# A change to a kernel

A Trainium2 kernel in raw Bass. Each change is traced through the code before it is run; then its result is given, and at the end why.

## The inputs

From the reference program:

~~~python
D_MODEL = 1024
BATCH = 1
SEQ = 1024
DEPTH = 1
MIX_WIDTH = D_MODEL
CONV_CH = MIX_WIDTH // 2
CONV_GROUPS = 8
CONV_WIDTH = 31
RWKV_HEAD = 64
RWKV_CH = MIX_WIDTH - CONV_CH
RWKV_HEADS = RWKV_CH // RWKV_HEAD
LORA_W = 32
LORA_A = 32
LORA_V = 32
LORA_G = 96
RWKV_IN = 3 * RWKV_CH + LORA_W + LORA_A + LORA_G
IN_COLS = 2 * CONV_CH + RWKV_IN
N_GROUPS = 4
EXPERTS_PER_GROUP = 8
N_EXPERTS = N_GROUPS * EXPERTS_PER_GROUP
TOP_K = 2
EXPERT_FF = 512
MOE_BLOCK = 512
PLE_DIM = 256
NORM_EPS = 1e-6
LN_EPS = 1e-5
GN_EPS = 64e-5
kernel_name = "hymba_conformer_rwkv7_hmoe"
~~~

The reference program's inputs, by name, type and shape:

~~~text
x: float32 [1, 1024, 1024]
p: float32 [1, 1, 1024, 256]
mix_norm: float32 [1, 1024]
w_in: float32 [1, 1024, 2720]
conv_w: float32 [1, 31, 512]
conv_b: float32 [1, 512]
conv_ln_g: float32 [1, 512]
conv_ln_b: float32 [1, 512]
rwkv_mu: float32 [1, 1696]
rwkv_w0: float32 [1, 512]
rwkv_w2: float32 [1, 32, 512]
rwkv_a0: float32 [1, 512]
rwkv_a2: float32 [1, 32, 512]
rwkv_g2: float32 [1, 96, 512]
rwkv_kk: float32 [1, 512]
rwkv_ka: float32 [1, 512]
rwkv_rk: float32 [1, 8, 64]
rwkv_gn_g: float32 [1, 512]
rwkv_gn_b: float32 [1, 512]
rwkv_v0: float32 [0, 512]
rwkv_v1: float32 [0, 512, 32]
rwkv_v2: float32 [0, 32, 512]
w_out: float32 [1, 1024, 1024]
ffn_norm: float32 [1, 1024]
router_group_w: float32 [1, 1024, 4]
router_group_b: float32 [1, 4]
router_expert_w: float32 [1, 4, 1024, 8]
router_expert_b: float32 [1, 4, 8]
expert_w_gate: float32 [1, 32, 1024, 512]
expert_w_up: float32 [1, 32, 1024, 512]
expert_w_down: float32 [1, 32, 512, 1024]
ple_norm: float32 [1, 1024]
ple_gate_w: float32 [1, 1024, 1024]
ple_proj_w: float32 [1, 256, 1024]
final_norm: float32 [1024]
~~~

## The kernel

This version passes the check below. Parts that the changes do not touch are left out, as marked.

~~~python
from contextlib import ExitStack
import numpy as np
import concourse.bass as bass
from concourse import mybir
F32 = mybir.dt.float32
BF16 = mybir.dt.bfloat16
I32 = mybir.dt.int32
U32 = mybir.dt.uint32
ALU = mybir.AluOpType
ACT = mybir.ActivationFunctionType
AX_X = mybir.AxisListType.X
P = 128
T = 1024
# ... lines 14 to 17 left out
PAIRS = 4
HD = 64
C = 64
NCH = T // C
TAPS = 31
G = 4
# ... lines 24 to 33 left out
LEVELS = (2, 4, 8, 16, 32)
# ... lines 35 to 58 left out
    both = lambda m: np.concatenate([m * (hj == 0), m * (hj == 1)], axis=1)
# ... lines 60 to 77 left out
class Chain:
    def __init__(self, eng, sem):
        self.eng, self.sem, self.base, self.n = eng, sem, 0, 0
    def link(self, ins):
        self.n += 1
        ins.then_inc(self.sem, 1)
        self.eng.wait_ge(self.sem, self.base + self.n)
    def enter(self, i, per):
        self.outer, self.per = self.base + self.n, per
        self.base, self.n = self.outer + i * per, 0
    def leave(self, count):
        assert self.n == self.per, (self.n, self.per)
        self.base, self.n = self.outer + count * self.per, 0
def program(nc, t):
    with ExitStack() as ctx:
        def sb(name, shape, dt=F32, where=ctx):
            return where.enter_context(nc.sbuf_tensor(name, shape, dt))
        def sem(name):
            return ctx.enter_context(nc.semaphore(name))
        ps = ctx.enter_context(nc.psum_tensor("ps", [P, 8, HALF], F32))
# ... lines 98 to 108 left out
        reset = sb("reset", [P, T], BF16)
# ... lines 110 to 113 left out
        PCH = sb("PCH", [P, NCH, PAIRS])
        def V(name, i=0, n=1, rows=P):
            return vec[0:rows, VCOL[name] + i:VCOL[name] + i + n]
        def VD(name, i):
            return vec[:, bass.ds(i + VCOL[name], 1)]
        def flat(x):
            return x[:, :, :].rearrange("p a c -> p (a c)")
        def flat2(x):
            return x.rearrange("p a b c -> p (a b c)")
        def twice(x):
            return x.unsqueeze(2).to_broadcast([P, PAIRS, 2, C])
        def over_pairs(m):
            return m.unsqueeze(1).to_broadcast([P, PAIRS, C])
        def over_pairs2(m):
            return m.rearrange("p (a c) -> p a c", a=2).unsqueeze(1).to_broadcast([P, PAIRS, 2, C])
        def K(name, n=None, rows=P):
            w = dict(_ccols)[name]
            return cst[0:rows, CCOL[name]:CCOL[name] + (n or w)]
        arena = sb("arena", [P, ARENA * 256])
        class Region:
            def __init__(self, kib):
                self.at = int(kib * 256)
            def take(self, *shape, rows=P):
                n = int(np.prod(shape))
                x = arena[0:rows, self.at:self.at + n]
                self.at += n
                assert self.at <= ARENA * 256
                if len(shape) == 1:
                    return x
                names = "abcde"[:len(shape)]
                return x.rearrange(f"p ({' '.join(names)}) -> p {' '.join(names)}",
                                   **{q: w for q, w in zip(names[1:], shape[1:])})
        m = Region(0)
        pk = m.take(NCH, PAIRS, 5, C)
        m = Region(80)
        uT = m.take(KT, T)
        wz = [m.take(KT * P) for s in range(3)]
        wa2 = m.take(P, rows=2 * 32)
        zr, zk, zv = (m.take(T + 1) for _ in range(3))
        zval = m.take(T)
        b_ld = m.take(T)
        b_e1 = m.take(T)
        b_c = m.take(T)
        b_a = m.take(T)
        b_rs = m.take(T)
        b_ks = m.take(T)
        b_t = m.take(T)
        b_kk = m.take(T)
        b_sq = m.take(T)
        lora_nrm = m.take(T)
        lora = lora_nrm[0:64, :]
        nrm = lora_nrm[64:66, :]
        wl = lora
        glu = m.take(TAPS - 1 + T)
# ... lines 168 to 187 stand in the diff
        squares = [hb[q] for q in (0, 1, 3, 4)]
        Ybd = m.take(NCH, 2, C)
        g2s = m.take(P, rows=96)
        bonesrk = m.take(P)
        gst = m.take(4, NCH)
        m = Region(0)
# ... lines 194 to 200 left out
        m = Region(160)
# ... lines 202 to 207 left out
        O1, O2, Os, slotm, rank, tbase = (m.take(TT, E) for _ in range(6))
        og, gl1, gl2 = (m.take(TT, G) for _ in range(3))
        esel, e2nd, o1, o2, ew = (m.take(TT, EPG) for _ in range(5))
        gmax, gtop, gsum, gp, m1, m2, etop, dm = (m.take(TT) for _ in range(8))
        cnt, nb, incl, excl = (m.take(E) for _ in range(4))
        ovc = m.take(OVF, E)
        ov = m.take(OVF + 1)
        m = Region(32)
# ... lines 216 to 221 left out
        m = Region(96)
# ... lines 223 to 227 left out
        m = Region(64)
        plew = m.take(KT, D)
        m = Region(96)
        projw = m.take(PLE // P, D)
        yg = [[m.take(D) for k in range(2)] for b in range(2)]
        hs, ns, ob, oq, th2 = ([m.take(D) for b in range(2)] for _ in range(5))
# ... lines 234 to 250 left out
        s_bdz = sem("s_bdz")
        s_bdx = [sem(f"s_bdx{b}") for b in range(2)]
        s_gram = [sem(f"s_gram{b}") for b in range(2)]
        s_turn = [sem(f"s_turn{b}") for b in range(2)]
# ... lines 255 to 260 stand in the diff
        s_ti = [sem(f"s_ti{b}") for b in range(2)]
        s_tt = [sem(f"s_tt{b}") for b in range(2)]
        s_scan = sem("s_scan")
        s_ru = sem("s_ru")
        s_s = sem("s_s"); s_y = sem("s_y")
        s_ti0 = [sem(f"s_ti0{b}") for b in range(2)]
        s_zero = sem("s_zero"); s_zf = sem("s_zf"); s_ycl = sem("s_ycl"); s_wout = sem("s_wout"); s_g2 = sem("s_g2")
# ... lines 268 to 285 left out
        NL = len(LEVELS)
        block = ctx.enter_context(nc.Block())
        @block.sync
        def _(sp):
# ... lines 290 to 299 left out
            with sp.Fori(1, TT // 2) as i:
# ... lines 301 to 306 left out
            with sp.Fori(0, PAIRS - 1) as j:
# ... lines 308 to 318 left out
                sp.dma_start(t["yconv"][j], yc[:, :]).then_inc(s_ycst, 16)
            for s in range(2):
                sp.wait_ge(s_zmm[s], 2 * PAIRS)
                sp.dma_start(wz[s][:, :], t["w_conv"][2 * (PAIRS - 1) + s]).then_inc(s_w[s], 16)
# ... lines 323 to 330 stand in the diff
            with sp.Fori(E, NBLK) as n:
                sp.dma_start(t["ybuf"][bass.ds(n * BLK, BLK), :], zero[:, :]).then_inc(s_zf, 16)
# ... lines 333 to 338 stand in the diff
                sp.wait_ge(s_gmm, p)
                sp.dma_start(g2s[:, :], t["g2"][p]).then_inc(s_g2, 16)
            sp.wait_ge(s_go, PAIRS)
            for b in range(2):
# ... lines 343 to 346 left out
            with sp.Fori(1, TT // 2) as i:
# ... lines 348 to 355 left out
            def block_rows(b, n):
                sp.dma_start(xb[b][:, :], t["xbuf"][bass.ds(n * BLK, BLK), :]).then_inc(s_xb[b], 16)
# ... lines 358 to 366 left out
            with sp.Fori(0, E // 2 - 1) as i:
# ... lines 368 to 376 left out
            with sp.Fori(0, OVF) as n:
                with sp.If(novf > n):
                    e = sp.value_load(ctl[0:1, bass.ds(n, 1)], min_val=0, max_val=E - 1)
# ... lines 380 to 382 left out
                    sp.dma_start(wg[0][:, :, :], t["wg"][bass.ds(e, 1)].rearrange("o (k p) f -> p (o k) f", p=P))\
                        .then_inc(s_wg[0], 16)
                    sp.dma_start(wu[0][:, :, :], t["wu"][bass.ds(e, 1)].rearrange("o (k p) f -> p (o k) f", p=P))\
                        .then_inc(s_wu[0], 16)
                    sp.wait_ge(s_dn, n + E)
                    sp.dma_start(wd[0][:, :, :], t["wd"][bass.ds(e, 1)].rearrange("o (k p) d -> p (o k) d", p=P))\
# ... lines 389 to 398 left out
            with sp.Fori(1, TT // 2) as i:
# ... lines 400 to 405 left out
        def _(pe):
            pe.sem_inc(s_zmm[2], 1)
            pe.wait_ge(s_const, 32)
            ident = K("ident")
            with pe.Fori(0, TT // 2) as i:
                for b in range(2):
                    pe.wait_ge(s_xn, 2 * i + b + 1)
                    pe.wait_ge(s_uT, 2 * i + b + 1)
                    for k in range(KT):
                        last = pe.transpose(ps[:, 2 * b + k // 4, (k % 4) * P:(k % 4 + 1) * P],
                                            xn[b][:, k * P:(k + 1) * P], ident)
# ... lines 417 to 430 left out
            with pe.Fori(0, PAIRS) as j:
# ... lines 432 to 448 left out
                for h in range(2):
                    last = pe.matmul(ps[64:66, 6 + h, :], K("sel2"), b_sq[:, h * HALF:(h + 1) * HALF],
# ... lines 451 to 459 left out
            pe.wait_ge(s_z[1], 2 * PAIRS + 1)
            pe.wait_ge(s_z[0], 2 * PAIRS + 1)
            def bank(b, q, w):
                return ps[:, 3 * b + q, 0:PAIRS * w].rearrange("p (a w) -> p a w", a=PAIRS)
# ... lines 464 to 503 stand in the diff
                        pe.wait_ge(s_ti[b], NL * i + lv + 1)
# ... lines 505 to 548 stand in the diff
            for h2 in range(2):
                for j in range(PAIRS):
                    last = pe.matmul(ps[:, 6 + h2, :], K("ones"), yconv[:, j, h2 * HALF:(h2 + 1) * HALF],
                                     start=(j == 0), stop=(j == PAIRS - 1))
            last.then_inc(s_lnm, 1)
            pe.wait_ge(s_lnc, PAIRS)
            for h2 in range(2):
                for j in range(PAIRS):
                    pe.wait_ge(s_lnsq, j + 1)
                    last = pe.matmul(ps[:, 6 + h2, :], K("ones"), squares[j][:, h2 * HALF:(h2 + 1) * HALF],
                                     start=(j == 0), stop=(j == PAIRS - 1))
            last.then_inc(s_lnq, 1)
            with pe.Fori(0, PAIRS) as p:
# ... lines 562 to 573 left out
                for n in range(NCH):
                    last = pe.matmul(ps[:, n // 8, (n % 8) * C:(n % 8 + 1) * C],
                                     Ybd[:, n, :, :].rearrange("p a c -> p (a c)"), K("istack"), start=True, stop=True)
# ... lines 577 to 581 left out
            with pe.Fori(0, TT // 2) as i:
# ... lines 583 to 591 left out
                for b in range(2):
# ... lines 593 to 595 left out
                    for k in range(KT):
                        last = pe.transpose(ps[:, 4 + k // 4, (k % 4) * P:(k % 4 + 1) * P], u2s[b][:, k * P:(k + 1) * P],
                                            ident)
# ... lines 599 to 605 left out
            pe.matmul(ps[:, 0, 0:TT * E], K("before"), flat(Os), start=True, stop=True)
            pe.matmul(ps[:, 1, 0:TT * E], K("ones"), flat(Os), start=True, stop=True).then_inc(s_cmm, 1)
            def turn_rows(n, b, q):
                pe.wait_ge(s_xb[b], 16 * q + 16)
                pe.wait_ge(s_xts, n + 1)
                for k in range(KT):
                    last = pe.transpose(ps[:, 4 + k // 4, (k % 4) * P:(k % 4 + 1) * P], xb[b][:, k * P:(k + 1) * P], ident)
# ... lines 613 to 664 left out
            def gate_tile(n, b, i):
# ... lines 666 to 672 left out
                for k in range(2):
                    last = pe.transpose(ps[:, 0, k * P:(k + 1) * P], pin[b][:, k * P:(k + 1) * P], ident)
# ... lines 675 to 687 left out
            with pe.Fori(0, TT // 2) as i:
# ... lines 689 to 691 left out
        def _(act):
            act.sem_inc(s_z[2], 1)
            act.sem_inc(s_y, 2)
# ... lines 695 to 697 left out
            with act.Fori(0, TT // 2) as i:
                mine.enter(i, 2)
                for b in range(2):
                    act.wait_ge(s_x[b], 16 * i + 16)
                    col = bass.ds(2 * i + b, 1)
                    mine.link(act.activation(b_e1[:, :], xin[b][:, 0:D], ACT.Square, accum_out=ssq[:, col]))
                    act.activation(std[:, col], ssq[:, col], ACT.Sqrt, scale=1.0 / D, bias=eps_rms[:, :]).then_inc(s_std, 1)
            mine.leave(TT // 2)
            def evac(s, n, out, func, rows=P, **kw):
                act.wait_ge(s_zmm[s], n + 1)
                act.activation(out, ps[0:rows, 2 * s:2 * s + 2, :].rearrange("p a c -> p (a c)"), func,
                               **kw).then_inc(s_z[s], 1)
            evac(0, 0, zr[0:64, 1:T + 1], ACT.Copy, 64)
            evac(1, 0, zk[0:96, 1:T + 1], ACT.Copy, 96)
# ... lines 712 to 716 left out
            with act.Fori(0, PAIRS) as j:
                act.wait_ge(s_dmm, j + 1)
                act.wait_ge(s_pair, j + 1)
                act.activation(b_ld[:, :], low, ACT.Tanh, scale=0.5, bias=w0h[:, bass.ds(j, 1)]).then_inc(s_dth, 1)
                evac(0, 2 * j + 1, zr[:, 1:T + 1], ACT.Copy)
                act.wait_ge(s_amm, j + 1)
                act.activation(b_a[:, :], low, ACT.Tanh, scale=0.5, bias=a0h[:, bass.ds(j, 1)]).then_inc(s_ath, 1)
                evac(1, 2 * j + 1, zk[:, 1:T + 1], ACT.Copy)
                evac(2, j + 1, zv[:, 1:T + 1], ACT.Copy)
# ... lines 726 to 731 left out
                act.activation(b_sq[:, :], b_kk[:, :], ACT.Square).then_inc(s_sq, 1)
                evac(0, 2 * j + 2, zval[:, :], ACT.Copy)
                act.wait_ge(s_ssmm, j + 1)
                act.activation(nrm[:, :], ps[64:66, 6:8, :].rearrange("p a c -> p (a c)"), ACT.Sqrt).then_inc(s_nrm, 1)
# ... lines 736 to 766 stand in the diff
            act.wait_ge(s_lnq, 1)
            act.activation(hb[2][:, :], low, ACT.Sqrt, scale=1.0 / 512, bias=eps_ln[:, :]).then_inc(s_lns, 1)
            lin, tnh = (hb[3], hb[0]), (hb[4], hb[1])
            for j in range(PAIRS):
# ... lines 771 to 773 left out
                act.activation(lin[j % 2][:, :], yconv[:, j, :], ACT.Identity, scale=lngh[:, j:j + 1],
# ... lines 775 to 777 left out
            with act.Fori(0, PAIRS) as p:
# ... lines 779 to 781 left out
                act.activation(gst[:, 2, :], gst[:, 1, :], ACT.Sqrt, scale=1.0 / HD, bias=eps_gn[:, :]).then_inc(s_gsd, 1)
# ... lines 783 to 785 left out
            with act.Fori(0, TT // 2) as i:
                mine.enter(i, 2)
                for b in range(2):
                    n = 2 * i + b
                    act.wait_ge(s_omm, n + 1)
                    tok = bass.ds(256 * i + P * b, P)
                    act.activation(yTs[b][:, 0:PAIRS, :], yconv[:, :, tok], ACT.Copy)
                    act.activation(yTs[b][:, PAIRS:KT, :], yT[:, :, tok], ACT.Copy).then_inc(s_yts, 1)
                for b in range(2):
                    n = 2 * i + b
                    act.wait_ge(s_h, n + 3)
                    mine.link(act.activation(osq[:, :], h[:, bass.ds(n, 1), :].rearrange("p o d -> p (o d)"), ACT.Square,
                                             accum_out=ssq2[:, bass.ds(n, 1)]))
                    act.activation(std2[:, bass.ds(n, 1)], ssq2[:, bass.ds(n, 1)], ACT.Sqrt, scale=1.0 / D,
                                   bias=eps_rms[:, :]).then_inc(s_sd2, 1)
                for b in range(2):
                    act.wait_ge(s_t2, 2 * i + b + 1)
                    act.activation(flat(u2T), ps[:, 4:6, :].rearrange("p a c -> p (a c)"), ACT.Copy).then_inc(s_u2T, 1)
            mine.leave(TT // 2)
            act.wait_ge(s_rte, 1)
            act.activation(flat(gl2), flat(gl2), ACT.Exp).then_inc(s_rta, 1)
# ... lines 807 to 813 left out
            def rows_turned(n):
                act.wait_ge(s_xtm, n + 1)
                act.activation(flat(xTs), ps[:, 4:6, :].rearrange("p a c -> p (a c)"), ACT.Copy).then_inc(s_xts, 1)
# ... lines 817 to 819 left out
            def hidden_turned(n):
                act.wait_ge(s_htm, n + 1)
                act.activation(flat(hTs), ps[:, 6, :], ACT.Copy).then_inc(s_hts, 1)
            def rows_out(n, b, q):
                act.wait_ge(s_dn, n + 1)
                act.wait_ge(s_yst[b], 16 * q + 16)
                act.activation(ys[b][:, :], ps[:, 2:4, :].rearrange("p a c -> p (a c)"), ACT.Copy).then_inc(s_ye, 1)
                act.wait_ge(s_ye, n + 2)
                act.dma_start(t["ybuf"][bass.ds(n * BLK, BLK), :], ys[b][:, :]).then_inc(s_yst[b], 16)
            rows_turned(0)
            hidden_tanh(0)
            with act.Fori(0, E // 2 - 1) as i:
# ... lines 832 to 844 left out
            with act.Fori(0, OVF) as m2:
# ... lines 846 to 858 left out
            def moe_norm(n, b):
                col = bass.ds(n, 1)
# ... lines 861 to 863 left out
            def embedding_turned(n):
                act.wait_ge(s_ptm, n + 1)
                act.activation(flat(pT), ps[:, 0, 0:PLE], ACT.Copy).then_inc(s_pT, 1)
            def gate_and_out(n, b):
                col = bass.ds(n, 1)
# ... lines 869 to 877 left out
            with act.Fori(0, TT // 2 - 1) as i:
                mine.enter(i, 4)
# ... lines 880 to 883 left out
            mine.leave(TT // 2 - 1)
# ... lines 885 to 890 left out
        def _(pool):
            pool.memset(glu[:, 0:TAPS - 1], 0.0).then_inc(s_pool, 1)
            pool.memset(reset[:, :], 1.0).then_inc(s_pool, 1)
            pool.wait_ge(s_pool, 2)
# ... lines 895 to 913 stand in the diff
                            pool.wait_ge(s_xmm[b], NL * i + lv - 1)
# ... lines 915 to 921 stand in the diff
                    pool.wait_ge(s_u2, 2 * i + b + 1)
                    pool.tensor_copy(u2[:, bass.ds(2 * i + b, 1), :].rearrange("p o d -> p (o d)"), u2s[b][:, :])\
                        .then_inc(s_u2c, 1)
            pool.wait_ge(s_slot, 2)
# ... lines 926 to 942 left out
        def _(dve):
# ... lines 944 to 955 left out
            with dve.Fori(0, TT // 2) as i:
                own.enter(i, 2)
                for b in range(2):
                    col = bass.ds(2 * i + b, 1)
# ... lines 960 to 962 left out
                for b in range(2):
                    dve.wait_ge(s_xT, 2 * i + b + 1)
                    for q in range(2):
                        gain = V("mixg", 4 * q, 4).unsqueeze(2).to_broadcast([P, 4, P])
                        last = dve.tensor_tensor(uT[:, 4 * q:4 * q + 4, bass.ds(256 * i + P * b, P)],
                                                 ps[:, 2 * b + q, :].rearrange("p (k c) -> p k c", k=4), gain, ALU.mult)
                    last.then_inc(s_uT, 1)
            own.leave(TT // 2)
# ... lines 971 to 973 left out
            def shift(z, out, mu, rows=P):
                own.link(dve.tensor_tensor(out, z[0:rows, 0:T], z[0:rows, 1:T + 1], ALU.subtract))
                return dve.scalar_tensor_tensor(out=out, in0=out, scalar=mu, in1=z[0:rows, 1:T + 1],
                                                op0=ALU.mult, op1=ALU.add)
            dve.wait_ge(s_z[0], 1)
            shift(zr, lora[:, :], V("mu_wa", rows=64), 64).then_inc(s_lora, 1)
            dve.wait_ge(s_z[1], 1)
            shift(zk, sg_lo[:, :], V("mu_g", rows=96), 96).then_inc(s_glo, 1)
# ... lines 982 to 984 left out
            def chunked(x):
                return x.rearrange("p (n c) -> p n c", c=C)
            with dve.Fori(0, PAIRS) as j:
                own.enter(j, 43)
                def packed(kind):
                    return pk[:, :, bass.ds(j, 1), kind, :].rearrange("p n o c -> p n (o c)")
# ... lines 991 to 1003 left out
                own.link(dve.tensor_tensor(b_t[:, :], zv[:, 0:T], zv[:, 1:T + 1], ALU.subtract))
                own.link(dve.scalar_tensor_tensor(out=packed(4), in0=chunked(b_t[:, :]), scalar=VD("mu_v", j),
                                                  in1=chunked(zv[:, 1:T + 1]), op0=ALU.mult, op1=ALU.add))
# ... lines 1007 to 1012 left out
                dve.tensor_copy(PCH[:, :, bass.ds(j, 1)], chunked(b_e1[:, :])[:, :, C - 1:C])
# ... lines 1014 to 1026 left out
                own.link(dve.scalar_tensor_tensor(out=glu[:, TAPS - 1:TAPS - 1 + T], in0=b_sq[:, :], scalar=1.0,
                                                  in1=zval[:, :], op0=ALU.add, op1=ALU.mult))
                dve.wait_ge(s_ycst, 16 * j + 16)
                def tap(s):
                    return convwh[:, bass.ds(j * TAPS + s, 1)]
                own.link(dve.tensor_scalar(yc[:, :], glu[:, 0:T], tap(0), VD("convb", j), ALU.mult, ALU.add))
                for s in range(1, TAPS):
                    ins = dve.scalar_tensor_tensor(out=yc[:, :], in0=glu[:, s:s + T], scalar=tap(s), in1=yc[:, :],
                                                   op0=ALU.mult, op1=ALU.add)
                    if s < TAPS - 1:
                        own.link(ins)
                ins.then_inc(s_yc, 1)
            own.leave(PAIRS)
# ... lines 1040 to 1082 stand in the diff
            own.link(dve.memset(Ybd[:, :, :, :], 0.0))
            low = ps[:, 6:8, :].rearrange("p a c -> p (a c)")
            dve.wait_ge(s_lnm, 1)
            for j in range(PAIRS):
                dve.scalar_tensor_tensor(out=yconv[:, j, :], in0=low, scalar=-1.0 / 512, in1=yconv[:, j, :],
# ... lines 1088 to 1092 left out
            for j in range(PAIRS):
                dve.tensor_tensor(yconv[:, j, :], yconv[:, j, :], hb[2][:, :], ALU.mult).then_inc(s_lnn, 1)
            lin, tnh = (hb[3], hb[0]), (hb[4], hb[1])
            for j in range(PAIRS):
                dve.wait_ge(s_lnt, 2 * j + 2)
                dve.scalar_tensor_tensor(out=yconv[:, j, :], in0=tnh[j % 2][:, :], scalar=1.0, in1=lin[j % 2][:, :],
# ... lines 1099 to 1102 left out
            with dve.Fori(0, PAIRS) as p:
                own.enter(p, 6)
                yv = Yall[:, :, bass.ds(p, 1), :].rearrange("p n o c -> p n (o c)")
                one = lambda kind: pk[:, :, bass.ds(p, 1), kind, :].rearrange("p n o c -> p n (o c)")
                wide = lambda x: x.unsqueeze(2).to_broadcast([x.shape[0], NCH, HD])
                own.link(dve.tensor_reduce(gst[:, 0, :], yv, AX_X, ALU.add))
                own.link(dve.tensor_scalar(gst[:, 0, :], gst[:, 0, :], -1.0 / HD, None, ALU.mult))
                dve.tensor_tensor(chunked(Yc[:, :]), yv, wide(gst[:, 0, :]), ALU.add).then_inc(s_gc, 1)
                dve.tensor_scalar(bonesrk[:, :], K("bones"), VD("rk", p), None, ALU.mult)
# ... lines 1112 to 1117 left out
                for h2 in range(2):
                    rows = slice(64 * h2, 64 * h2 + 64)
                    last = dve.tensor_tensor(Ybd[rows, :, h2, :], chunked(Yc[rows, :]), wide(gst[rows, 3, :]), ALU.mult)
# ... lines 1121 to 1127 left out
                dve.tensor_tensor(yT[:, bass.ds(p, 1), :].rearrange("p o d -> p (o d)"), b1[:, :], banks(4), ALU.mult)\
                    .then_inc(s_go, 1)
            own.leave(PAIRS)
# ... lines 1131 to 1133 left out
            with dve.Fori(0, TT // 2) as i:
                own.enter(i, 2)
                for b in range(2):
# ... lines 1137 to 1139 left out
                    dve.tensor_tensor(h[:, bass.ds(n, 1), :].rearrange("p o d -> p (o d)"), banks(2 * b), xo[b][:, :],
                                      ALU.add).then_inc(s_h, 1)
                for b in range(2):
                    n = 2 * i + b
                    dve.wait_ge(s_sd2, n + 1)
                    own.link(dve.reciprocal(rstd2[:, bass.ds(n, 1)], std2[:, bass.ds(n, 1)]))
# ... lines 1146 to 1169 left out
            four = lambda x: x.rearrange("p t (g e) -> p t g e", g=G)
# ... lines 1171 to 1181 left out
            dve.tensor_tensor(flat(Os), flat(O1), flat(O2), ALU.add).then_inc(s_rte, 1)
# ... lines 1183 to 1289 left out
def kernel(**inputs):
# ... lines 1291 to 1332 left out
    t["yconv"] = nc.dram_tensor("dr_yconv", (PAIRS, P, T), F32, kind="Internal").ap()
# ... lines 1334 to 1338 left out
~~~

## The check

Each version is built for the chip and then run in the instruction-level simulator with its race detector on. The run must end, and the outputs must be finite and agree with the reference within bounds. A version can fail by a data race, a semaphore race, a deadlock, NaN or inf, wrong values, a read of memory that it has not written, or a refusal by the build. The simulator fills memory that was never written with NaN and refuses most reads of bytes that still belong to an earlier tile.

## Change 1, to the kernel above

~~~diff
--- before.py
+++ after.py
@@ -168,20 +168,24 @@
         yc = m.take(T)
         xin = [zr, zk]
         xn = [zv, zval]
+        Yall = pk[:, :, :, 0, :]
         m = Region(80)
-        Yall = m.take(NCH, PAIRS, HD)
-        yconv = m.take(PAIRS, T)
-        bdx = [m.take(PAIRS * 5, 2, C) for b in range(2)]
-        ktb = [[m.take(PAIRS, P) for b in range(2)] for q in range(2)]
-        vtk = [m.take(PAIRS, HD) for b in range(2)]
-        aak, arb, ark = ([m.take(PAIRS, 2, C) for b in range(2)] for _ in range(3))
+        four = lambda *shape: [[m.take(*shape) for b in range(2)] for u in range(2)]
+        bdar = four(PAIRS * 2, 2, C)
+        bdbkv = [m.take(PAIRS * 3, 2, C) for b in range(2)]
+        btk, ktk = four(PAIRS, P), four(PAIRS, P)
+        vtk = four(PAIRS, HD)
+        aak, arb, ark = four(PAIRS, 2, C), four(PAIRS, 2, C), four(PAIRS, 2, C)
+        TiT2 = four(PAIRS, 2, C)
         LT = [m.take(PAIRS, C) for b in range(2)]
         Loff = [[m.take(PAIRS, 2, C) for q in range(2)] for b in range(2)]
-        Ti2, TiT2, X2 = ([m.take(PAIRS, 2, C) for b in range(2)] for _ in range(3))
+        Ti, Xc = ([m.take(PAIRS, C) for b in range(2)] for _ in range(2))
+        X2 = [m.take(PAIRS, 2, C) for b in range(2)]
         R, U, S0, S1, Stmp = (m.take(PAIRS, HD) for _ in range(5))
         S = [S0, S1]
         zero = m.take(D)
-        m = Region(112)
+        m = Region(96)
+        yconv = m.take(PAIRS, T)
         yT = m.take(PAIRS, T)
         wout = m.take(KT, D)
         hb = [m.take(T) for _ in range(5)]
@@ -255,6 +259,7 @@
         s_msk = [sem(f"s_msk{b}") for b in range(2)]
         s_tok = [sem(f"s_tok{b}") for b in range(2)]
         s_loff = [sem(f"s_loff{b}") for b in range(2)]
+        s_xc = [sem(f"s_xc{b}") for b in range(2)]
         s_xmm = [sem(f"s_xmm{b}") for b in range(2)]
         s_x2 = [sem(f"s_x2{b}") for b in range(2)]
         s_tmm = [sem(f"s_tmm{b}") for b in range(2)]
@@ -323,8 +328,6 @@
             sp.wait_ge(s_yc, PAIRS)
             sp.dma_start(t["yconv"][PAIRS - 1], yc[:, :]).then_inc(s_ycst, 16)
             sp.wait_ge(s_ycst, 16 * (PAIRS + 1))
-            for j in range(PAIRS):
-                sp.dma_start(yconv[:, j, :], t["yconv"][j]).then_inc(s_ycl, 16)
             sp.wait_ge(s_zero, 1)
             with sp.Fori(0, NBLK) as n:
                 sp.dma_start(t["xbuf"][bass.ds(n * BLK, BLK), :], zero[:, :]).then_inc(s_zf, 16)
@@ -333,6 +336,8 @@
             sp.wait_ge(s_zf, 16 * ZEROS)
             sp.wait_ge(s_y, NCH + 2)
             sp.wait_ge(s_s, NCH + 1)
+            for j in range(PAIRS):
+                sp.dma_start(yconv[:, j, :], t["yconv"][j]).then_inc(s_ycl, 16)
             sp.dma_start(g2s[:, :], t["g2"][0]).then_inc(s_g2, 16)
             sp.dma_start(wout[:, :, :], t["w_out"].rearrange("(k p) d -> p k d", p=P)).then_inc(s_wout, 16)
             with sp.Fori(1, PAIRS) as p:
@@ -464,40 +469,69 @@
             scan6 = ps[:, 6, 0:PAIRS * HD].rearrange("p (a w) -> p a w", a=PAIRS)
             scan6u = ps[:, 6, 256:512].rearrange("p (a w) -> p a w", a=PAIRS)
             scan7 = ps[:, 7, 0:PAIRS * HD].rearrange("p (a w) -> p a w", a=PAIRS)
-            def bd(b, p, kind):
-                return bdx[b][:, 5 * p + kind, :, :].rearrange("p a c -> p (a c)")
             def two(x, p):
                 return x[:, p, :, :].rearrange("p a c -> p (a c)")
-            pe.wait_ge(s_s, 1)
-            with pe.Fori(0, NCH // 2) as i:
-                for b in range(2):
-                    c = 2 * i + b
-                    ar = [pk[:, bass.ds(c, 1), p, 0:2, :].rearrange("p o a c -> p (o a c)") for p in range(PAIRS)]
+            def scan_r(i, u, b):
+                c = 2 * i + b
+                pe.wait_ge(s_tt[b], NL * i + NL)
+                pe.wait_ge(s_y, c + 2)
+                pe.wait_ge(s_s, c + 1)
+                for p in range(PAIRS):
+                    pe.matmul(scan6[:, p, :], two(bdar[u][b], 2 * p), S[b][:, p, :], start=True, stop=False)
+                    last = pe.matmul(scan6[:, p, :], two(aak[u][b], p), vtk[u][b][:, p, :], start=False, stop=True)
+                last.then_inc(s_scan, 1)
+            def scan_u(i, u, b):
+                pe.wait_ge(s_ru, 4 * i + 2 * b + 1)
+                for p in range(PAIRS):
+                    last = pe.matmul(scan6u[:, p, :], two(TiT2[u][b], p), R[:, p, :], start=True, stop=True)
+                last.then_inc(s_scan, 1)
+            def scan_sy(i, u, b):
+                pe.wait_ge(s_ru, 4 * i + 2 * b + 2)
+                for p in range(PAIRS):
+                    pe.matmul(scan7[:, p, :], btk[u][b][:, p, :], U[:, p, :], start=True, stop=False)
+                    last = pe.matmul(scan7[:, p, :], ktk[u][b][:, p, :], vtk[u][b][:, p, :], start=False, stop=True)
+                last.then_inc(s_scan, 1)
+                for p in range(PAIRS):
+                    pe.matmul(scan6[:, p, :], two(bdar[u][b], 2 * p + 1), S[b][:, p, :], start=True, stop=False)
+                    pe.matmul(scan6[:, p, :], two(arb[u][b], p), U[:, p, :], start=False, stop=False)
+                    last = pe.matmul(scan6[:, p, :], two(ark[u][b], p), vtk[u][b][:, p, :], start=False, stop=True)
+                last.then_inc(s_scan, 1)
+            def prepare(i, u, scan):
+                def step(f, b):
+                    if scan:
+                        f(i - 1, 1 - u, b)
+                for b in range(2):
+                    ar = [pk[:, bass.ds(2 * i + b, 1), p, 0:2, :].rearrange("p o a c -> p (o a c)") for p in range(PAIRS)]
                     pe.wait_ge(s_bdx[b], i + 1)
                     for p in range(PAIRS):
-                        last = pe.matmul(bank(b, 0, P)[:, p, :], bd(b, p, 2), ar[p], start=True, stop=True)
+                        last = pe.matmul(bank(b, 0, P)[:, p, :], two(bdbkv[b], 3 * p), ar[p], start=True, stop=True)
                     last.then_inc(s_gram[b], 1)
                     for p in range(PAIRS):
-                        last = pe.matmul(bank(b, 1, P)[:, p, :], bd(b, p, 3), ar[p], start=True, stop=True)
+                        last = pe.matmul(bank(b, 1, P)[:, p, :], two(bdbkv[b], 3 * p + 1), ar[p], start=True, stop=True)
                     last.then_inc(s_gram[b], 1)
+                    if scan:
+                        pe.wait_ge(s_tt[b], NL * i)
                     for p in range(PAIRS):
-                        last = pe.transpose(bank(b, 2, P)[:, p, :], bd(b, p, 2), ident)
+                        last = pe.transpose(bank(b, 2, P)[:, p, :], two(bdbkv[b], 3 * p), ident)
                     last.then_inc(s_turn[b], 1)
+                step(scan_r, 0)
                 for b in range(2):
                     pe.wait_ge(s_msk[b], 3 * i + 2)
                     for p in range(PAIRS):
-                        last = pe.transpose(bank(b, 0, P)[:, p, :], bd(b, p, 3), ident)
+                        last = pe.transpose(bank(b, 0, P)[:, p, :], two(bdbkv[b], 3 * p + 1), ident)
                     last.then_inc(s_turn[b], 1)
                     pe.wait_ge(s_msk[b], 3 * i + 3)
                     for p in range(PAIRS):
-                        last = pe.matmul(bank(b, 1, HD)[:, p, :], bd(b, p, 4), K("istack"), start=True, stop=True)
+                        last = pe.matmul(bank(b, 1, HD)[:, p, :], two(bdbkv[b], 3 * p + 2), K("istack"),
+                                         start=True, stop=True)
                     last.then_inc(s_turn[b], 1)
                 for b in range(2):
                     pe.wait_ge(s_tok[b], 3 * i + 1)
                     pe.wait_ge(s_ti0[b], i + 1)
                     for p in range(PAIRS):
-                        last = pe.transpose(bank(b, 2, P)[:, p, :], two(TiT2[b], p), ident)
+                        last = pe.matmul(bank(b, 2, C)[:, p, :], two(TiT2[u][b], p), K("istack"), start=True, stop=True)
                     last.then_inc(s_tmm[b], 1)
+                step(scan_u, 0)
                 for lv in range(NL):
                     for b in range(2):
                         pe.wait_ge(s_loff[b], NL * i + lv + 1)
@@ -505,44 +539,36 @@
                         if lv == 0:
                             pe.wait_ge(s_tok[b], 3 * i + 3)
                         for p in range(PAIRS):
-                            last = pe.matmul(bank(b, 0, P)[:, p, :], two(Loff[b][lv % 2], p), two(Ti2[b], p),
+                            last = pe.matmul(bank(b, 0, C)[:, p, :], two(Loff[b][lv % 2], p), Ti[b][:, p, :],
                                              start=True, stop=True)
                         last.then_inc(s_xmm[b], 1)
+                    if lv < 3:
+                        step((scan_sy, scan_r, scan_sy)[lv], (0, 1, 1)[lv])
                     for b in range(2):
                         if lv > 0:
                             pe.wait_ge(s_tt[b], NL * i + lv)
-                        pe.wait_ge(s_x2[b], NL * i + lv + 1)
                         if lv < NL - 1:
+                            pe.wait_ge(s_xc[b], (NL - 1) * i + lv + 1)
                             for p in range(PAIRS):
-                                last = pe.matmul(bank(b, 1, P)[:, p, :], two(TiT2[b], p), two(X2[b], p),
+                                last = pe.matmul(bank(b, 1, C)[:, p, :], two(TiT2[u][b], p), Xc[b][:, p, :],
                                                  start=True, stop=True)
                             last.then_inc(s_tmm[b], 1)
+                        pe.wait_ge(s_x2[b], NL * i + lv + 1)
                         for p in range(PAIRS):
-                            last = pe.matmul(bank(b, 2, P)[:, p, :], two(X2[b], p), two(TiT2[b], p),
+                            last = pe.matmul(bank(b, 2, P)[:, p, :], two(X2[b], p), two(TiT2[u][b], p),
                                              start=True, stop=True)
                         last.then_inc(s_tmm[b], 1)
-                for b in range(2):
-                    pe.wait_ge(s_tt[b], NL * i + NL)
-                    pe.wait_ge(s_y, 2 * i + b + 2)
-                    pe.wait_ge(s_s, 2 * i + b + 1)
-                    for p in range(PAIRS):
-                        pe.matmul(scan6[:, p, :], bd(b, p, 0), S[b][:, p, :], start=True, stop=False)
-                        last = pe.matmul(scan6[:, p, :], two(aak[b], p), vtk[b][:, p, :], start=False, stop=True)
-                    last.then_inc(s_scan, 1)
-                    pe.wait_ge(s_ru, 4 * i + 2 * b + 1)
-                    for p in range(PAIRS):
-                        last = pe.matmul(scan6u[:, p, :], two(TiT2[b], p), R[:, p, :], start=True, stop=True)
-                    last.then_inc(s_scan, 1)
-                    pe.wait_ge(s_ru, 4 * i + 2 * b + 2)
-                    for p in range(PAIRS):
-                        pe.matmul(scan7[:, p, :], ktb[0][b][:, p, :], U[:, p, :], start=True, stop=False)
-                        last = pe.matmul(scan7[:, p, :], ktb[1][b][:, p, :], vtk[b][:, p, :], start=False, stop=True)
-                    last.then_inc(s_scan, 1)
-                    for p in range(PAIRS):
-                        pe.matmul(scan6[:, p, :], bd(b, p, 1), S[b][:, p, :], start=True, stop=False)
-                        pe.matmul(scan6[:, p, :], two(arb[b], p), U[:, p, :], start=False, stop=False)
-                        last = pe.matmul(scan6[:, p, :], two(ark[b], p), vtk[b][:, p, :], start=False, stop=True)
-                    last.then_inc(s_scan, 1)
+                    if lv == 1:
+                        step(scan_u, 1)
+            pe.wait_ge(s_s, 1)
+            prepare(0, 0, False)
+            with pe.Fori(0, NCH // 4 - 1) as i:
+                prepare(2 * i + 1, 1, True)
+                prepare(2 * i + 2, 0, True)
+            prepare(NCH // 2 - 1, 1, True)
+            for b in range(2):
+                for f in (scan_r, scan_u, scan_sy):
+                    f(NCH // 2 - 1, 1, b)
             pe.wait_ge(s_y, NCH + 2)
             pe.wait_ge(s_s, NCH + 1)
             pe.wait_ge(s_ycl, 16 * PAIRS)
@@ -736,31 +762,52 @@
                 evac(1, 2 * j + 2, b_sq[:, :], ACT.Tanh, scale=0.5)
             def bank(b, q, w):
                 return ps[:, 3 * b + q, 0:PAIRS * w]
-            act.wait_ge(s_bdz, 2)
-            with act.Fori(0, NCH // 2) as i:
-                for b in range(2):
-                    act.wait_ge(s_y, 2 * i + b + 1)
+            def block_diagonal(i, u):
+                for b in range(2):
                     for hd in range(2):
                         rows = slice(64 * hd, 64 * hd + 64)
-                        src = pk[rows, bass.ds(2 * i + b, 1), :, :, :].rearrange("p o a k c -> p (o a k) c")
-                        last = act.activation(bdx[b][rows, :, hd, :], src, ACT.Copy)
+                        for out, kinds in ((bdar[u][b], slice(0, 2)), (bdbkv[b], slice(2, 5))):
+                            src = pk[rows, bass.ds(2 * i + b, 1), :, kinds, :].rearrange("p o a k c -> p (o a) k c")
+                            out = out.rearrange("p (a k) h c -> p a k h c", a=PAIRS)
+                            last = act.activation(out[rows, :, :, hd, :], src, ACT.Copy)
                     last.then_inc(s_bdx[b], 1)
+            def y_out(i, b):
+                act.wait_ge(s_scan, 8 * i + 4 * b + 4)
+                act.activation(Yall[:, bass.ds(2 * i + b, 1), :, :].rearrange("p o a c -> p (o a) c"),
+                               ps[:, 6, 0:PAIRS * HD].rearrange("p (a c) -> p a c", a=PAIRS), ACT.Copy).then_inc(s_y, 1)
+            def prepare(i, u, scan, more):
                 for b in range(2):
                     act.wait_ge(s_turn[b], 3 * i + 1)
-                    act.activation(flat(ktb[0][b]), bank(b, 2, P), ACT.Copy).then_inc(s_tok[b], 1)
+                    act.activation(flat(btk[u][b]), bank(b, 2, P), ACT.Copy).then_inc(s_tok[b], 1)
                 for b in range(2):
                     act.wait_ge(s_turn[b], 3 * i + 2)
-                    act.activation(flat(ktb[1][b]), bank(b, 0, P), ACT.Copy).then_inc(s_tok[b], 1)
+                    act.activation(flat(ktk[u][b]), bank(b, 0, P), ACT.Copy).then_inc(s_tok[b], 1)
                     act.wait_ge(s_turn[b], 3 * i + 3)
-                    act.activation(flat(vtk[b]), bank(b, 1, HD), ACT.Copy).then_inc(s_tok[b], 1)
+                    act.activation(flat(vtk[u][b]), bank(b, 1, HD), ACT.Copy).then_inc(s_tok[b], 1)
                 for lv in range(NL):
                     for b in range(2):
                         act.wait_ge(s_xmm[b], NL * i + lv + 1)
-                        act.activation(flat2(X2[b]), bank(b, 0, P), ACT.Copy).then_inc(s_x2[b], 1)
-                for b in range(2):
-                    act.wait_ge(s_scan, 8 * i + 4 * b + 4)
-                    act.activation(Yall[:, bass.ds(2 * i + b, 1), :, :].rearrange("p o a c -> p (o a c)"),
-                                   ps[:, 6, 0:PAIRS * HD], ACT.Copy).then_inc(s_y, 1)
+                        if lv < NL - 1:
+                            act.activation(flat(Xc[b]), bank(b, 0, C), ACT.Copy).then_inc(s_xc[b], 1)
+                        for hd in range(2):
+                            rows = slice(64 * hd, 64 * hd + 64)
+                            last = act.activation(X2[b][rows, :, hd, :],
+                                                  ps[rows, 3 * b, 0:PAIRS * C].rearrange("p (a c) -> p a c", a=PAIRS),
+                                                  ACT.Copy)
+                        last.then_inc(s_x2[b], 1)
+                    if scan and lv in (1, 3):
+                        y_out(i - 1, (lv - 1) // 2)
+                    if more and lv == 3:
+                        block_diagonal(i + 1, 1 - u)
+            act.wait_ge(s_bdz, 8)
+            block_diagonal(0, 0)
+            prepare(0, 0, False, True)
+            with act.Fori(0, NCH // 4 - 1) as i:
+                prepare(2 * i + 1, 1, True, True)
+                prepare(2 * i + 2, 0, True, True)
+            prepare(NCH // 2 - 1, 1, True, False)
+            for b in range(2):
+                y_out(NCH // 2 - 1, b)
             for j in range(PAIRS):
                 act.wait_ge(s_lnc, j + 1)
                 act.activation(squares[j][:, :], yconv[:, j, :], ACT.Square).then_inc(s_lnsq, 1)
@@ -895,19 +942,18 @@
             pool.memset(reset[:, :].rearrange("p (n c) -> p n c", c=C)[:, :, 0:1], 0.0).then_inc(s_pool, 1)
             pool.wait_ge(s_pair, PAIRS + 1)
             pool.wait_ge(s_ycst, 16 * (PAIRS + 1))
-            for b in range(2):
-                pool.memset(bdx[b][:, :, :, :], 0.0).then_inc(s_bdz, 1)
+            for x in bdar[0] + bdar[1] + bdbkv + X2:
+                pool.memset(x, 0.0).then_inc(s_bdz, 1)
             pool.memset(zero[:, :], 0.0).then_inc(s_zero, 1)
             pool.memset(S[0][:, :, :], 0.0).then_inc(s_s, 1)
-            pool.wait_ge(s_bdz, 2)
+            pool.wait_ge(s_bdz, 8)
             own = Chain(pool, s_pool)
             own.n = 3
-            with pool.Fori(0, NCH // 2) as i:
-                own.enter(i, 2)
+            def prepare(i, u):
                 for b in range(2):
                     pool.wait_ge(s_msk[b], 3 * i + 1)
-                    own.link(pool.tensor_tensor(TiT2[b], twice(LT[b][:, :, :]), over_pairs2(K("first2")), ALU.mult))
-                    pool.tensor_tensor(TiT2[b], TiT2[b], over_pairs2(K("ident")), ALU.add).then_inc(s_ti0[b], 1)
+                    own.link(pool.tensor_tensor(TiT2[u][b], twice(LT[b][:, :, :]), over_pairs2(K("first2")), ALU.mult))
+                    pool.tensor_tensor(TiT2[u][b], TiT2[u][b], over_pairs2(K("ident")), ALU.add).then_inc(s_ti0[b], 1)
                 for lv in range(NL):
                     for b in range(2):
                         if lv >= 2:
@@ -915,7 +961,11 @@
                         mask = cst[:, CCOL["levels2"] + lv * P:CCOL["levels2"] + (lv + 1) * P]
                         pool.tensor_tensor(Loff[b][lv % 2][:, :, :, :], twice(LT[b][:, :, :]), over_pairs2(mask),
                                            ALU.mult).then_inc(s_loff[b], 1)
-            own.leave(NCH // 2)
+            with pool.Fori(0, NCH // 4) as i:
+                own.enter(i, 4)
+                prepare(2 * i, 0)
+                prepare(2 * i + 1, 1)
+            own.leave(NCH // 4)
             pool.sem_inc(s_u2c, 2)
             with pool.Fori(0, TT // 2) as i:
                 for b in range(2):
@@ -1040,43 +1090,61 @@
             dve.wait_ge(s_ycst, 16 * (PAIRS + 1))
             def bank(b, q, w):
                 return ps[:, 3 * b + q, 0:PAIRS * w].rearrange("p (a w) -> p a w", a=PAIRS)
-            with dve.Fori(0, NCH // 2) as i:
-                own.enter(i, 2)
+            def scan_r(i, b):
+                dve.wait_ge(s_scan, 8 * i + 4 * b + 1)
+                dve.tensor_copy(flat(R), ps[:, 6, 0:256]).then_inc(s_ru, 1)
+            def scan_u(i, b):
+                dve.wait_ge(s_scan, 8 * i + 4 * b + 2)
+                dve.tensor_copy(flat(U), ps[:, 6, 256:512]).then_inc(s_ru, 1)
+            def scan_s(i, b):
+                dve.wait_ge(s_scan, 8 * i + 4 * b + 3)
+                own.link(dve.tensor_tensor(flat(Stmp), ps[:, 7, 0:256], flat(S[b]), ALU.add))
+                decay = PCH[:, bass.ds(2 * i + b, 1), :].rearrange("p o a -> p (o a)").unsqueeze(2)\
+                    .to_broadcast([P, PAIRS, HD])
+                dve.tensor_tensor(S[1 - b][:, :, :], Stmp[:, :, :], decay, ALU.mult).then_inc(s_s, 1)
+            def prepare(i, u, scan):
+                def step(f, b):
+                    if scan:
+                        f(i - 1, b)
                 for b in range(2):
                     dve.wait_ge(s_gram[b], 2 * i + 1)
                     g1, g2 = bank(b, 0, P), bank(b, 1, P)
                     dve.tensor_tensor(LT[b][:, :, :], g1[:, :, 0:C], over_pairs(K("strict")), ALU.mult)\
                         .then_inc(s_msk[b], 1)
-                    dve.tensor_tensor(arb[b][:, :, :, :], twice(g1[:, :, C:P]), over_pairs2(K("incl2")), ALU.mult)\
+                    dve.tensor_tensor(arb[u][b], twice(g1[:, :, C:P]), over_pairs2(K("incl2")), ALU.mult)\
                         .then_inc(s_msk[b], 1)
                     dve.wait_ge(s_gram[b], 2 * i + 2)
-                    dve.tensor_tensor(aak[b][:, :, :, :], twice(g2[:, :, 0:C]), over_pairs2(K("strict2")), ALU.mult)
-                    dve.tensor_tensor(ark[b][:, :, :, :], twice(g2[:, :, C:P]), over_pairs2(K("incl2")), ALU.mult)\
+                    dve.tensor_tensor(aak[u][b], twice(g2[:, :, 0:C]), over_pairs2(K("strict2")), ALU.mult)
+                    dve.tensor_tensor(ark[u][b], twice(g2[:, :, C:P]), over_pairs2(K("incl2")), ALU.mult)\
                         .then_inc(s_msk[b], 1)
+                step(scan_r, 0)
                 for b in range(2):
                     dve.wait_ge(s_tmm[b], 2 * NL * i + 1)
-                    dve.tensor_copy(flat2(Ti2[b]), ps[:, 3 * b + 2, :]).then_inc(s_ti[b], 1)
+                    dve.tensor_copy(Ti[b][:, :, :], bank(b, 2, C)).then_inc(s_ti[b], 1)
+                step(scan_u, 0)
                 for lv in range(NL):
+                    if lv == 2:
+                        step(scan_u, 1)
                     for b in range(2):
                         if lv < NL - 1:
                             dve.wait_ge(s_tmm[b], 2 * NL * i + 2 * lv + 2)
-                            dve.tensor_tensor(flat2(Ti2[b]), flat2(Ti2[b]), ps[:, 3 * b + 1, :], ALU.add)\
+                            dve.tensor_tensor(Ti[b][:, :, :], Ti[b][:, :, :], bank(b, 1, C), ALU.add)\
                                 .then_inc(s_ti[b], 1)
                         dve.wait_ge(s_tmm[b], 2 * NL * i + min(2 * lv + 3, 2 * NL))
-                        dve.tensor_tensor(flat2(TiT2[b]), flat2(TiT2[b]), ps[:, 3 * b + 2, :], ALU.add)\
+                        dve.tensor_tensor(flat2(TiT2[u][b]), flat2(TiT2[u][b]), ps[:, 3 * b + 2, :], ALU.add)\
                             .then_inc(s_tt[b], 1)
-                for b in range(2):
-                    c = 2 * i + b
-                    dve.wait_ge(s_scan, 4 * c + 1)
-                    dve.tensor_copy(flat(R), ps[:, 6, 0:256]).then_inc(s_ru, 1)
-                    dve.wait_ge(s_scan, 4 * c + 2)
-                    dve.tensor_copy(flat(U), ps[:, 6, 256:512]).then_inc(s_ru, 1)
-                    dve.wait_ge(s_scan, 4 * c + 3)
-                    own.link(dve.tensor_tensor(flat(Stmp), ps[:, 7, 0:256], flat(S[b]), ALU.add))
-                    decay = PCH[:, bass.ds(c, 1), :].rearrange("p o a -> p (o a)").unsqueeze(2)\
-                        .to_broadcast([P, PAIRS, HD])
-                    dve.tensor_tensor(S[1 - b][:, :, :], Stmp[:, :, :], decay, ALU.mult).then_inc(s_s, 1)
-            own.leave(NCH // 2)
+                    if lv < 3:
+                        step((scan_s, scan_r, scan_s)[lv], (0, 1, 1)[lv])
+            prepare(0, 0, False)
+            with dve.Fori(0, NCH // 4 - 1) as i:
+                own.enter(i, 4)
+                prepare(2 * i + 1, 1, True)
+                prepare(2 * i + 2, 0, True)
+            own.leave(NCH // 4 - 1)
+            prepare(NCH // 2 - 1, 1, True)
+            for b in range(2):
+                for f in (scan_r, scan_u, scan_s):
+                    f(NCH // 2 - 1, b)
             dve.wait_ge(s_y, NCH + 2)
             dve.wait_ge(s_s, NCH + 1)
             dve.wait_ge(s_zf, 16 * ZEROS)
~~~

### Trace

1. The diff, hunk by hunk.
 - Arena: `Yall` becomes `pk[:, :, :, 0, :]`. `bdx` splits into `bdar` (four) and `bdbkv` (two). `btk`, `ktk`, `vtk`, `aak`, `arb`, `ark`, `TiT2` get a parity `u`. `Ti` and `Xc` are compact, and `yconv` is taken in Region(96).
 - Semaphores: `s_xc` is new.
 - SP: the `yconv` loads move below the `s_y`/`s_s` waits.
 - PE: scan steps of pair i-1 are interleaved into `prepare(i)`, on banks 0-5 plus 6 and 7. Products with `Ti`/`Xc` are 64 wide.
 - ACT: `block_diagonal`, `y_out`, compact and diagonal copies of X.
 - Pool: eight memsets, and a loop over two pairs per trip.
 - DVE: the scan is interleaved, with 4 links per trip.

2. Space, in KiB per partition: `bdar` 80-96, `bdbkv` 96-108, `btk` 108-116, `ktk` 116-124, `vtk` 124-128, `aak`/`arb`/`ark` 128-152, `TiT2` 152-160, `LT` 160-162, `Loff` 162-170, `Ti`/`Xc` 170-174, `X2` 174-178, `R` to `Stmp` 178-183, `zero` 183-187. The phase-one region, from its printed takes, ends near 188.6, so this fits. `yconv` stays at 96-112 and `yT` at 112, so the later layout is unmoved.

3. Do the new memsets hit live phase-one data? `bdar`/`bdbkv` lie on `uT` (80-112); `X2` lies on `b_sq` and the lora tile; `zero` lies on `glu` and `yc`. Pool first waits `s_pair` ≥ 5 and `s_ycst` ≥ 80. The last `yc` store needs the last convolution, which needs `zval` and `b_sq` of the last pair, which need their projection matmuls. The `s_ycst` wait closes it. The memset count is 4+2+2 = 8, matching `wait_ge(s_bdz, 8)` on both engines.

4. Indices. In `bdar`, 2p and 2p+1 are kinds 0 and 1; in `bdbkv`, 3p, 3p+1 and 3p+2 are kinds 2, 3 and 4. The ACT copy has out [64,4,k,64] and source [64,4,k,64], with k = 2 or 3. These are three free dims, input and output on the same partitions. Gram uses 3p and 3p+1, the v turn 3p+2, scan_r 2p, y 2p+1. All agree with the old kinds.

5. Algebra of compact operands. `TiT2` is block diagonal, so `TiT2.T @ istack` stacks both heads' Ti as [128,64]. `Loff.T @ Ti` gives compact X. `TiT2.T @ Xc` gives the compact addend for `Ti`. `X2.T @ TiT2` needs block-diagonal X: ACT writes rows 0-63 at hd 0 and rows 64-127 at hd 1, and the other halves hold the Pool zeros. No later write to `X2` touches them.

6. Parity. PE runs prepare(0,u=0); trips i=0,1,2 give pairs 1..6 with u = 1,0,1,0,1,0; then prepare(7,u=1). Steps pass (i-1, 1-u), and the tail uses (7, u=1). Pool does pairs 0..7 in four trips with u = 0,1. These match.

7. Reuse of parity buffers. Pair i overwrites what pair i-2 used, last read by PE in `scan_sy` at lv 2 of prepare(i-1). DVE writes `arb[u]` after `s_gram` of pair i, a later PE matmul; the Trainium skill says MATMULs start and complete in program order (TensorE page). Pool writes `TiT2[u]` after `s_msk` 3i+1, behind the same gram. ACT writes `btk[u]` after `s_turn` 3i+1. All are ordered.

8. `bdar[1-u]` rewritten by `block_diagonal(i+1, 1-u)` at lv 3: can PE still be reading it for pair i-1? Just before, `y_out(i-1, 1)` waits `s_scan` ≥ 8(i-1)+8, the last matmul of that pair. `bdbkv` is single: its last reader is the turn counted as `s_turn` 3i+3, which ACT awaited before its levels. Closed.

9. `Yall` on top of `pk` kind 0. `y_out(i-1,b)` writes chunk 2(i-1)+b. PE's gram for that chunk ran in prepare(i-1), before the awaited `s_scan`; ACT's own read of it ran at lv 3 of prepare(i-2). Future chunks are other addresses. Whether left-out lines near 1112 use `one(0)` is not shown; the bonus needs r, k and v only, by the name `bonesrk`, so no printed line reads a stale kind 0.

10. PSUM banks 3b+q. Gram into q=0: the last reader was ACT's X2 copy at lv 4, whose `s_x2` PE awaited. q=1: DVE's last add is `s_ti` number 5 of the pair, awaited at lv 4 of that pair. q=2: the last add is `s_tt` NL*i, awaited by the new line before the transpose. Within levels, q=2 at lv 0 follows `s_ti` NL*i+1; q=0 at lv+1 follows `s_x2`, which comes after both the Xc and X2 reads; q=1 follows `s_ti`. At lv 0, `s_tok` 3i+3 covers ACT's reads of q=0 and q=1. Nothing collides.

11. Banks 6 and 7. scan_r for chunk c waits `s_y` ≥ c+2, with 2 preset, so y of c-1 has been read; scan_u waits for the R read, scan_sy for the U read. Bank 7 of c+1 comes after R of c+1, issued by DVE behind its Stmp read, and `s_s` ≥ c+2 was awaited too. Group starts in bank 6 are sequential per p; no other group is open when a `start=True` clears bits.

12. Deadlock, middle pair i=3 (scan pair 2, chunks 4 and 5). PE: grams, then scan_r(4) needs `s_y` 6 and `s_s` 5, supplied at lv 3 and lv 2 of prepare(2). DVE masks both b before scan_r, so the `s_msk` waits are met. scan_u(4) needs `s_ru` 9, given before DVE's Ti copies; those copies need tmm, which PE issues before scan_u. lv 0: scan_sy(4) needs `s_ru` 10, given before DVE's levels. lv 1: scan_r(5) needs `s_y` 7 from ACT after its lv 1 copies, whose xmm were issued earlier, and `s_s` 6 from DVE after the lv 0 adds. scan_u(5) needs `s_ru` 11, after the lv 1 adds, whose tmm were issued before. lv 2: scan_sy(5) needs `s_ru` 12, which DVE gives at the top of lv 2. ACT reaches y_out(2,1) at lv 3. No cycle.

13. First and last. Pair 0 has no scan; ACT's block_diagonal(1,1) at lv 3 follows. Final: `s_scan` = 64, `s_y` = 18 = NCH+2, `s_s` = 17. The tail order on PE is r,u,sy for each b; DVE follows r,u,s and ACT y. Fine.

14. Counts. `s_xc`: four per pair, wait (NL-1)i+lv+1. tmm: 1+4·2+1 = 10 = 2·NL, and DVE's `min` gives 10 at lv 4. DVE chain: two scan_s per scanning prepare, so 4 per trip, leave(3), then 2+2 more: 16 as before. Pool: 2+2 per trip, over 4 trips, 16.

15. Same-engine reads on DVE. Ti's add follows tmm, which PE issued after awaiting `s_ti`; TiT2's add likewise through `s_tt` or `s_ti0`. Stmp is linked. S[b] passes through `s_s`, PE and `s_scan`. `LT` and, from one pair to the next, `Loff` are rewritten only behind the next gram, which lies past xmm of lv 4, itself after `s_loff`.

16. `yconv` loads at 96-112 lie on `bdbkv` and part of `btk`. SP waits `s_y` 18 first; the last y copy follows all PE reads. The store to DRAM was awaited by `s_ycst`. PE awaits `s_ycl`, and no scan step needs it. `zero` overlaps `Ybd` (180-188); DVE awaits `s_zf` before that memset.

17. Names: `four` in the DVE body is local there; the allocator's lambda sees the current `m`. Two more semaphores cannot be totalled from the print.

18. Weighing: no fault met. The riskiest access is ACT's early rewrite of `bdar[1-u]`, together with `Yall` over `pk`; the waits on `s_scan` in `y_out` close both. The residue is unseen lines and builder limits. The forecast is that it passes.

Verdict before the run: it passes the check (chance of passing: 88 in 100).

### Result

The version passed the check.

## Why change 1 passed

A near version failed with a data race:

~~~text
PsumBankConflict: PSUM bank conflict (core 0): PE WRITE(ps) and the earlier DVE READ(ps) both use PSUM bank 2, partitions 0-31, and nothing orders them: the earlier instruction is DVE instruction #291 and engine PE is only synchronized with DVE instructions through #290.
Prior Instruction I-4332 : DVE TensorTensor wait:S[s_tmm0]>=10 out=[dt.float32@arena_set+38912:[[49152, 128], [1, 512]]] in=[dt.float32@arena_set+38912:[[49152, 128], [1, 512]], dt.float32@ps_set+1024:[[4096, 128], [1, 512]]] op=AluOpType.add  update:S[s_tt0]++1
[cut]
~~~

From that version to this one:

~~~diff
--- before.py
+++ after.py
@@ -510,4 +510,6 @@
                         last = pe.matmul(bank(b, 1, P)[:, p, :], two(bdbkv[b], 3 * p + 1), ar[p], start=True, stop=True)
                     last.then_inc(s_gram[b], 1)
+                    if scan:
+                        pe.wait_ge(s_tt[b], NL * i)
                     for p in range(PAIRS):
                         last = pe.transpose(bank(b, 2, P)[:, p, :], two(bdbkv[b], 3 * p), ident)
@@ -547,5 +549,5 @@
                             pe.wait_ge(s_tt[b], NL * i + lv)
                         if lv < NL - 1:
-                            pe.wait_ge(s_xc[b], NL * i + lv + 1)
+                            pe.wait_ge(s_xc[b], (NL - 1) * i + lv + 1)
                             for p in range(PAIRS):
                                 last = pe.matmul(bank(b, 1, C)[:, p, :], two(TiT2[u][b], p), Xc[b][:, p, :],
~~~

The weak point is PSUM bank 2, which is `bank(0, 2, P)`. DVE's last `TiT2` add of a pair reads it, and the next pair's first PE transpose writes it. In the kernel before the change, `pe.wait_ge(s_tt[b], NL * i + NL)` stood at the scan, before the next pair's transposes. The change moves that wait into `scan_r`, which `prepare` issues after them, so it comes too late.

The near version had nothing in its place. Its message names a DVE TensorTensor that waits for `s_tmm0` ≥ 10, reads `ps_set+1024` (512 fp32 per bank, so bank 2) and updates `s_tt0`: the level-4 add of pair 0. The PE side is cut from the message. It is likely the transpose of `two(bdbkv[b], 3 * p)` in pair 1. The passing version issues `pe.wait_ge(s_tt[b], NL * i)` just before it, and at i = 1 that is 5, the count this add supplies. The second hunk mends another fault, which the message does not report: ACT raises `s_xc[b]` only NL - 1 = 4 times a pair, so `NL * i + lv + 1` would ask for 6 at level 0 of pair 1, where only 5 can have come, and PE would not get past that wait. Step 14 counted this wait correctly.

The deciding rule is in the message and in the Trainium skill's PSUM page: two engines must not use one bank and quadrant unordered. The skill says the hardware raises `PSUM_COLLISION` instead of stalling. The chip was not run.

The trace in hindsight. The forecast was right. Step 10 decided it: the last `TiT2` add of the previous pair is covered by "`s_tt` NL*i, awaited by the new line before the transpose". The near version's message confirms that this was the exposed bank. Its arena offset 38912 is 152 KiB at 256 floats per KiB, the start of `TiT2` in step 2. Recounting steps 12 to 14 gives `s_scan` 64, `s_y` 18, `s_s` 17, 10 increments of `s_tmm` per pair and 16 links on DVE and on Pool. Step 9 assumed that left-out lines never use `one(0)`, and step 17 left the semaphore total open; the pass settles both for this check.

To carry over. When a scan step is moved past the next pair's matmuls on PE, list every wait that moves with it, and check each PSUM bank which those matmuls write for a reader that only the moved wait had covered.
